# A change to a kernel

A Trainium2 kernel in raw Bass. Each change is traced through the code before it is run; then its result is given, and at the end why.

## The inputs

From the reference program:

~~~python
D_MODEL = 1024
BATCH = 1
SEQ = 512
DEPTH = 2
D_BRANCH = 512
M_HEADS = 4
M_HEAD_DIM = D_BRANCH // M_HEADS
M_CHUNK = 64
M_CONV = 4
R_BLOCKS = 8
R_BLOCK_DIM = D_BRANCH // R_BLOCKS
R_CONV = 4
R_C = 8.0
A_HEADS = 8
A_HEAD_DIM = D_BRANCH // A_HEADS
IDX_HEADS = 8
IDX_DIM = 64
TOPK_MAX = 256
Q_BLOCK = 128
ROPE_THETA = 10000.0
D_FF = 3 * D_MODEL
FFN_CONV = 3
EPS = 1e-6
IN_SPLITS = (
    2 * D_BRANCH,
    D_BRANCH,
    D_BRANCH,
    M_HEADS,
    M_HEADS,
    D_BRANCH,
    D_BRANCH,
    D_BRANCH,
    D_BRANCH,
    D_BRANCH,
    IDX_HEADS * IDX_DIM,
    IDX_DIM,
    IDX_HEADS,
    3 * D_MODEL,
)
N_IN = sum(IN_SPLITS)
CHUNK = 64
D_RWKV = D_MODEL // 2
HEAD_SIZE = 64
N_HEADS = D_RWKV // HEAD_SIZE
D_DECAY_LORA = max(32, int(round(1.8 * D_MODEL ** 0.5 / 32)) * 32)
D_AAA_LORA = max(32, int(round(1.8 * D_MODEL ** 0.5 / 32)) * 32)
D_MV_LORA = max(32, int(round(0.7 * D_MODEL ** 0.5 / 32)) * 32)
D_POOL = D_MODEL // 2
N_MOD = 6 * D_MODEL
def setup_inputs(seed=0):
    out = dict(first_inputs(seed))
    for name, value in second_inputs(seed + 1).items():
        if name != "x":
            out[name + "_2"] = value
    return out
def setup_inputs(seed=0):
    import zlib
    import numpy as np
    out = dict(_drawn_inputs(seed))
    spreads = {}
    factors = {'mlstm_conv_b': 5.5,
     'mlstm_i_bias': 64.0,
     'mlstm_norm': 5.305,
     'rglru_b_a': 44.713,
     'rglru_b_x': 23.775,
     'ffn_conv_b': 3.239,
     'norm_final': 2.729,
     'v_down_2': 2.987,
     'mu_v_2': 7.021,
     'w_up_2': 8.0,
     'a0_2': 8.0,
     'v0_2': 64.0,
     'v_up_2': 2.956,
     'k_k_2': 15.22,
     'k_a_2': 4.192,
     'lnx_g_2': 10.987,
     'lnx_b_2': 60.595,
     'pool_scale_2': 9.388,
     'norm_ffn': 4.118,
     'norm2_g_2': 3.491}
    for name, (base, spread) in spreads.items():
        noise = np.random.default_rng([zlib.crc32(name.encode()), seed]).standard_normal(out[name].shape)
        drawn = base * np.exp(spread * noise) if base else spread * noise
        out[name] = __import__('jax').numpy.asarray(drawn.astype(out[name].dtype))
    for name, factor in factors.items():
        out[name] = (out[name] * factor).astype(out[name].dtype)
    return out
~~~

## The kernel

This version passes the check below. Parts that the changes do not touch are left out, as marked.

~~~python
import math
from collections import namedtuple
from contextlib import ExitStack, contextmanager
import numpy as np
import concourse.bass as bass
from concourse import mybir
FP32 = mybir.dt.float32
FP32R = mybir.dt.float32r
ALU = mybir.AluOpType
ACT = mybir.ActivationFunctionType
AX = mybir.AxisListType
P = 128
# ... lines 13 to 17 left out
DB = 512
BT = DB // P
SLOT = 256
M_HEADS = 4
A_HEADS = 8
# ... lines 23 to 38 left out
def constants():
# ... lines 40 to 44 left out
    cols["ident"] = (p == c)
# ... lines 46 to 79 left out
    def sem(self, name):
        if name not in self.sems:
            if name not in self.idle and self.made < self.MOST:
                self.idle[name] = self.ctx.enter_context(self.nc.semaphore(name))
                self.made += 1
            self.sems[name] = self.idle.pop(name if name in self.idle else next(iter(self.idle)))
        if name not in self.used and not name.startswith(self.LASTING):
            self.used.append(name)
        return self.sems[name]
# ... lines 89 to 94 left out
        last = [n for n in nums if n + 1 not in nums]
# ... lines 96 to 108 left out
        self.core = core
# ... lines 110 to 142 left out
class Schedule:
# ... lines 144 to 152 left out
        self.end = u
# ... lines 154 to 174 left out
    def load(self, sp, names, more=True):
        at = [s.name for s in self.sections].index(names[0])
        secs = self.sections[at:at + len(names)]
        after = self.sections[at + len(names):at + len(names) + 1] if more else []
        for n, sec in enumerate(secs):
# ... lines 180 to 183 left out
            elif sec.pairs > 2:
# ... lines 185 to 193 left out
class Kernel:
    SQ, NTMP, RSTD, ROWS = 17, 12, 14, 27
    def __init__(self, tag, other=None, nc=None, ctx=None, const_dram=None):
        self.tag = tag
        if other is not None:
# ... lines 199 to 201 left out
            self.pad, self.ps, self.values = other.pad, other.ps, other.values
            return
        self.nc = nc
        self.core = core = Core(nc, ctx)
# ... lines 206 to 214 left out
        self.values = flat[:, 48 * S:52 * S + 16].rearrange("p (j h n) -> p j h n", j=4, h=4)
# ... lines 216 to 218 left out
        self.ps = ctx.enter_context(nc.psum_tensor("banks", [P, 8, S], FP32))
# ... lines 220 to 226 left out
    def c(self, name):
        a, b = CONST_COLS[name]
        return self.const[:, a:b]
# ... lines 230 to 238 left out
    def params(self, bank=5):
        nc, core, ps = self.nc, self.core, self.ps
# ... lines 241 to 253 left out
        def pe_part(pe):
            pe.wait_ge(came, 16 * n_dma)
            for b in (0, 1):
                last = nc.tensor.transpose(ps[:, bank, b * P:(b + 1) * P], self.rows[:, b, :], self.c("ident"))
# ... lines 258 to 270 left out
    def pe_feature(self, pe, u, spent=None, between=None, done=0):
        ring, hi, lo = self.ring, self.hi, self.lo
        for s in (0, 1):
# ... lines 274 to 276 left out
            for t in (0, 1):
                b = 2 * s + t
                if b < done:
                    continue
# ... lines 281 to 320 left out
        sem = self.core.sem
# ... lines 322 to 335 left out
    def six_dve(self, dve, n, j):
# ... lines 337 to 341 left out
        elif j == 1:
# ... lines 343 to 359 left out
    def spread_pe(self, pe, n, rstd, bank, wait=True):
        if wait:
            pe.wait_ge(n.rstd, 1)
        for t in range(ST):
            ins = self.nc.tensor.matmul(self.ps[:, bank, t * P:t * P + P], rstd[:, t:t + 1].to_broadcast([P, P]),
                                        self.c("ident"), start=True, stop=True)
# ... lines 366 to 376 left out
    def rstd_dve(self, dve, n):
# ... lines 378 to 381 left out
        self.nc.vector.reciprocal(r, r).then_inc(n.rstd, 1)
# ... lines 383 to 435 left out
    def tiles(self, a, n):
        return self.arena[:, a:a + n, :]
# ... lines 438 to 440 left out
    def tiles(self, a, n):
        return self.arena[:, a:a + n, :]
# ... lines 443 to 445 left out
    def merge(self, srcs, gate, acc_at, prod_at, out, first_bank=None, last_gates=None):
        nc, core, ring, ps, A = self.nc, self.core, self.ring, self.ps, self.arena
        u = self.u0["branch"]
        sem = core.sem
# ... lines 450 to 456 left out
        def act_part(act):
            for b in range(n_br):
# ... lines 459 to 461 left out
                if b or not first_made:
                    nc.scalar.activation(dst, self.tiles(srcs[b], 4), ACT.Copy).then_inc(y_hi, 1)
# ... lines 464 to 472 left out
        def pe_part(pe):
            for b in range(n_br):
# ... lines 475 to 478 left out
                for s in (0, 1):
# ... lines 480 to 482 left out
                    for t in range(4):
# ... lines 484 to 486 left out
                        elif first_made:
# ... lines 488 to 498 left out
        def dve_part(dve):
            def lo_of(b):
                dve.wait_ge(y_hi, b + 1 - first_made)
                hl = slice(4 * (b % 2), 4 * (b % 2) + 4)
                nc.vector.tensor_tensor(self.lo[:, hl, :], self.tiles(srcs[b], 4),
# ... lines 504 to 538 left out
class Outer:
    def __init__(self, k, tag, name, pairs, source, base=0, gate=None, first=2, cut=False):
# ... lines 541 to 546 left out
        self.order = [4, 5, 6, 7, 0, 1, 2, 3]
# ... lines 548 to 564 left out
    def slot_pe(self, pe, i, s, first):
# ... lines 566 to 571 left out
        for kk in range(width):
            op = self.base + 2 * s + kk
            for m in range(KD):
# ... lines 575 to 581 left out
                elif kk == width - 1 and m == KD - 1:
                    ins.then_inc(ring.done[s], 1)
    def last_pe(self, pe, between):
# ... lines 585 to 589 left out
        for n, m in enumerate(self.order):
            cols = slice(m * P, m * P + P)
            for kk in (0, 1):
# ... lines 593 to 597 left out
                elif n == KD - 1 and kk == 1:
                    ins.then_inc(ring.done[s], 1)
                elif kk == 1:
# ... lines 601 to 603 left out
        last = self.pairs - 1
# ... lines 605 to 645 left out
    def add_dve(self, dve, n):
        k, m = self.k, self.order[n]
# ... lines 648 to 663 left out
    def norm(self, gain, shift=None, both=False):
# ... lines 665 to 676 left out
        def act_part(act):
            self.act(act)
            k.schedule.hi(act, last_u, 0)
            for i in range(KD):
                k.square_act(act, n, i, self.order[i])
# ... lines 682 to 703 left out
    def norm_twice(self, nxt):
        k, n, last_u = self.k, self.n, self.u0 + self.pairs
        ps, nc = k.ps, k.nc
        r1, r12 = (k.token_cols(j) for j in (0, 1))
        roots = k.arena[:, k.RSTD, 0:2 * ST]
        def sums(pe, i):
            pe.wait_ge(n.squared, i + 1)
            k.sum_columns(pe, n, k.sq(i), nxt.sum_cols[:, self.order[i], :], i == 0, i == KD - 1).then_inc(n.summed, 1)
# ... lines 712 to 723 left out
        def act_part(act):
            self.act(act)
            k.schedule.hi(act, last_u, 0)
            for i in range(KD):
                k.square_act(act, n, i, self.order[i], pairs=False)
# ... lines 729 to 732 left out
        def dve_part(dve):
# ... lines 734 to 745 left out
            nc.vector.reciprocal(roots, roots).then_inc(n.rstd, 1)
# ... lines 747 to 756 left out
class First(Kernel):
    AQ, AK, AV, QI, KI, SC, YB, T = 0, 4, 8, 12, 16, 17, 21, 25
    conv_tiles = {'mconv': 8, 'rconv': 4}
    YA, YC = QI, AQ
# ... lines 761 to 801 left out
    def derive(self, dve):
        pass
# ... lines 804 to 831 left out
    def top_rounds(self, dve, qt, r0, r1):
        A, w, best = self.arena, (qt + 1) * P, self.small[:, 0:8]
        total = A[:, self.SC + qt, 0:w]
        left = A[:, self.SC, 2 * P:2 * P + w] if qt == 1 else A[:, self.AV + 2, 0:w]
        for r in range(r0, r1):
            src = total if r == 0 else left
# ... lines 838 to 841 left out
        if r1 == TOP_K // 8:
            self.nc.vector.tensor_scalar(total, left, TAKEN / 2, NEG, ALU.is_ge, ALU.mult)
    def branch_inputs(self, n, rope_dram, small_dram, before, after=None, raw=None):
        nc, core, ring, ps, A = self.nc, self.core, self.ring, self.ps, self.arena
        u, sem, pad = self.u0, core.sem, self.pad
# ... lines 847 to 849 left out
        relu = [A[:, self.AV, :], A[:, self.AV + 1, :]]
# ... lines 851 to 857 left out
        R0 = A[0:4, self.AV + 3, :]
# ... lines 859 to 864 left out
        wax = A[:, self.KI, :].rearrange("p (j m e) -> p j m e", m=2, j=BT)
# ... lines 866 to 885 left out
        cent, sq_ok, var_ok, std_ok, y_ok, yt, yt_used = (sem("centred"), sem("squared"), sem("var"), sem("std"),
# ... lines 887 to 919 left out
        def aw_pe(pe):
            pe.wait_ge(rows_ok, 1)
            for tt in range(ST):
                last = nc.tensor.transpose(ps[:, 6, 8 * tt:8 * tt + 8], aw_rows[:, tt * P:tt * P + P],
                                           self.c("ident")[64:72, 64:72])
            last.then_inc(aw_t, 1)
        def am_pe(pe):
            pe.wait_ge(am_rows, 1)
            for tt in range(ST):
                cols = slice(tt * P, tt * P + P)
                for i, r in ((0, R1), (4, R2)):
                    last = nc.tensor.transpose(ps[:, 6, tt * 8 + i:tt * 8 + i + 4], r[:, cols],
                                               self.c("ident")[0:4, 0:4])
            last.then_inc(am_t, 1)
        def index_pe(pe, qt, hs):
            w = (qt + 1) * P
            for h in hs:
                c = (ST - 1 - qt) * A_HEADS + h
# ... lines 938 to 941 left out
                if qt == ST - 1:
                    pe.wait_ge(turn_used, 4 + h // 2)
                rows = slice(64 * (h % 2), 64 * (h % 2) + 64)
                nc.tensor.matmul(ps[:, 4 + c % 2, 0:w], A[rows, self.QI + h // 2, qt * P:qt * P + P],
                                 A[rows, self.KI, 0:w], start=True, stop=True).then_inc(logits, 1)
        def score_pe(pe, h):
# ... lines 948 to 954 left out
            nc.tensor.matmul(ps[:, 7, :], self.c("ident")[0:4, h:h + 1].to_broadcast([4, P]), R0,
# ... lines 956 to 959 left out
        def value_pe(pe, h):
# ... lines 961 to 965 left out
            for tt in range(ST):
                for j in range(tt + 1):
                    lhs = prob[:, off[j] + (tt - j) * P:off[j] + (tt - j) * P + P]
                    last = nc.tensor.matmul(value_at[:, tt, 0:P + 1], lhs, self.values[:, j, h, :],
# ... lines 970 to 981 left out
        def turn_pe(pe, h):
            pe.wait_ge(y_ok, h + 1)
            if h < 2:
                pe.wait_ge(rl_ok, 8)
            elif h == 3:
                pe.wait_ge(yt_used, 2)
            for tt in range(ST):
                last = nc.tensor.transpose(ps[:, turn_bank[h], tt * P:tt * P + P], num[:, h * ST + tt, :],
                                           self.c("ident"))
            last.then_inc(yt, 1)
        def late_turns_pe(pe):
            turn_pe(pe, 2)
            turn_pe(pe, 3)
        def late_turns_dve(dve):
            for h in (3, 2):
                dve.wait_ge(yt, h + 1)
# ... lines 998 to 1000 left out
        def pe_part(pe):
# ... lines 1002 to 1054 left out
            self.token_half(pe, u["av"], 1, {1: lambda: turn_pe(pe, 0), 2: lambda: turn_pe(pe, 1)})
# ... lines 1056 to 1062 left out
        def index_act(act, qt, hs):
            w = (qt + 1) * P
            for h in hs:
                c = (ST - 1 - qt) * A_HEADS + h
# ... lines 1067 to 1108 left out
        def act_part(act):
# ... lines 1110 to 1159 left out
            for b in range(4):
                self.wait_tile(act, u["mv"], 3)
                nc.scalar.activation(self.values[:, b, :, 0:P], ps[:, b, :].rearrange("p (h d) -> p h d", h=4),
# ... lines 1163 to 1207 left out
            for h in (0, 1):
                act.wait_ge(yt, h + 1)
# ... lines 1210 to 1215 left out
            for b in range(4):
                self.wait_tile(act, u["av"], 3)
                nc.scalar.activation(A[:, self.AV + b, :], ps[:, b, :], ACT.Copy).then_inc(ring.bank_free[b], 1)
# ... lines 1219 to 1245 left out
        def index_weights_dve(dve):
            dve.wait_ge(aw_t, 1)
            ts_(gate_tm[:, :, 8:16], ps[:, 6, 0:32].rearrange("p (t c) -> p t c", t=ST), A_HEADS ** -0.5, None, ALU.mult)
            dve.drain()
        def index_sum(dve, qt, hs):
            w = (qt + 1) * P
            total = A[:, self.SC + qt, 0:w]
            for h in hs:
                c = (ST - 1 - qt) * A_HEADS + h
                g = gate_tm[:, qt, 8 + h:9 + h]
                dve.wait_ge(relu_ok, c + 1)
                if h == 0:
                    ts_(total, relu[c % 2][:, 0:w], g, None, ALU.mult).then_inc(relu_used, 1)
                else:
                    stt_(total, relu[c % 2][:, 0:w], g, total, ALU.mult, ALU.add).then_inc(relu_used, 1)
                dve.drain()
            if hs[-1] == A_HEADS - 1:
                diag = total[:, qt * P:qt * P + P]
# ... lines 1264 to 1290 left out
        def value_dve(dve, h):
            head = lambda v: v[:, 4 * h:4 * h + 4]
            blocks = lambda v: v.rearrange("p (t d) -> p t d", t=ST)
            wide = lambda v: head(v).unsqueeze(2).to_broadcast([P, ST, P])
# ... lines 1295 to 1304 left out
            nc.vector.reciprocal(head(rcp), head(rcp))
# ... lines 1306 to 1322 left out
        def lru_constants(dve):
# ... lines 1324 to 1328 left out
            nc.vector.reciprocal(p0, p0)
# ... lines 1330 to 1368 left out
        def dve_part(dve):
# ... lines 1370 to 1373 left out
            nc.vector.memset(self.values[:, :, :, P:P + 1], 1.0)
# ... lines 1375 to 1449 left out
            value_dve(dve, 2)
            lru_weight(dve, 2)
            self.top_rounds(dve, 2, 12, 16)
            gap_dve(dve, 3)
            self.schedule.lo(dve, u["mo"] + 1, 0)
            var_dve(dve, 2)
            prob_dve(dve, 3)
            lru_scan(dve, 2)
            lru_gate(dve, 1)
            lru_gate(dve, 2)
            self.top_rounds(dve, 1, 0, 4)
            self.schedule.lo(dve, u["mo"] + 1, 1)
            value_dve(dve, 3)
            lru_weight(dve, 3)
            var_dve(dve, 3)
            lru_scan(dve, 3)
            dve.wait_ge(std_ok, 1)
            nc.vector.reciprocal(stat, stat)
            dve.drain()
            dve.wait_ge(mo_ok, 1)
            for h in range(M_HEADS):
                y = A[:, self.MQ + h, :].rearrange("p (t d) -> p t d", t=ST)
                tt_(y, y, stat[:, 4 * h:4 * h + 4].unsqueeze(2).to_broadcast([P, ST, P]), ALU.mult)
                dve.drain()
                tt_(y, y, A[:, self.MO:self.MO + 4, h * P:h * P + P], ALU.mult).then_inc(y_ok, 1)
                if h == 0:
                    self.schedule.lo(dve, u["av"] + 1, 0)
            lru_gate(dve, 3)
            nc.vector.tensor_copy(A[:, self.SC, 0:P], self.c("causal_neg"))
            dve.drain()
        return Parts(sp_part, pe_part, act_part, dve_part)
    def gates_attention(self):
# ... lines 1482 to 1490 stand in the diff
        total = self.small[:, 66:98]
        SC = 64 ** -0.5
        order = [3, 2, 1, 0]
        gates_ok = sem("gates_ok")
        heads_pe, heads_dve, heads_used, heads_left = self.late_turns
        keys_ok, heads_turned = sem("turned_used"), sem("m_y_t")
        gate_out, spent, half_hi, half_lo = sem("gate_out"), sem("gate_spent"), sem("branch_half_hi"), sem("branch_half_lo")
        LEAD, HEAD_STEPS, TILE_STEPS = 4, 5, 6 * KD
        def gate_steps(pe, first, count):
            for q in range(first, first + count):
                i, rest = divmod(q, 4 * KD)
                b, k = divmod(rest, KD)
                s, t = divmod(b, 2)
                if k == 0 and t == 0:
                    pe.wait_ge(ring.split[s], u + i + 1)
                if k == 0:
                    pe.wait_ge(ring.bank_free[b], u + i)
                w = [v[:, s].rearrange("p (k n) -> p k n", k=KD)[:, k, t * P:t * P + P] for v in (ring.hi, ring.lo)]
                last = three_pass(nc, ps[:, b, :], w, (self.hi[:, k, :], self.lo[:, k, :]), k == 0, k == KD - 1)
                if k == KD - 1:
                    last.then_inc(ring.done[s] if t else ring.tile[s], 1)
                elif i == 5 and b == 3 and k in (1, 3):
                    last.then_inc(spent, 1)
        def gate_copies(dve, first, end):
            for q in range(first, end):
                i, b = divmod(q, 4)
                self.wait_tile(dve, u + i, b)
                if q < M_HEADS:
                    dve.wait_ge(heads_turned, q + 1)
                nc.vector.tensor_copy(A[:, self.GATES + q, :], ps[:, b, :]).then_inc(ring.bank_free[b], 1)
                dve.drain().then_inc(gate_out, 1)
        def steps(n0, h):
            return LEAD + n0 * TILE_STEPS + HEAD_STEPS * h
        def made(n0, h):
            return min(steps(n0, h), 4 * TILE_STEPS) // KD
        def slots_done(a, b):
            return [divmod(q, 2) for q in range(a // 2, b // 2)]
        def score_pe(pe, n0, p):
            qt, c = order[n0], n0 * A_HEADS + 2 * p
            n = (qt + 1) * P
            if c:
                pe.wait_ge(biased, c)
            for h in (2 * p, 2 * p + 1):
# ... lines 1534 to 1544 stand in the diff
            for h in range(A_HEADS):
                c = n0 * A_HEADS + h
                if h % 2 and h < A_HEADS - 1:
                    score_pe(pe, n0, (h + 1) // 2)
                pe.wait_ge(p_sum, c + 1)
                if h:
                    pe.wait_ge(pt_ok, c)
                elif n0:
                    pe.wait_ge(yt_ok, n0)
                else:
                    pe.wait_ge(heads_left, 1)
                for j in range(qt + 1):
                    last = nc.tensor.transpose(ps[:, 5, j * P:j * P + P], prob[c % 2][:, j * P:j * P + P],
# ... lines 1558 to 1583 stand in the diff
            for h in range(A_HEADS):
                c = n0 * A_HEADS + h
                act.wait_ge(negmax, c + 1)
                nc.scalar.activation(prob[c % 2][:, 0:n], prob[c % 2][:, 0:n], ACT.Exp, bias=mx[:, c % 2:c % 2 + 1],
# ... lines 1588 to 1594 stand in the diff
                for i, s in slots_done(made(n0, h - 1) if h else made(n0 - 1, A_HEADS) if n0 else 0, made(n0, h)):
                    self.schedule.hi(act, u + i + 1, s)
            a, b = made(n0 - 1, A_HEADS - 1) if n0 else 0, made(n0, A_HEADS - 1) if n0 < 3 else 24
            def sigmoid():
                act.wait_ge(gate_out, b)
                gates = self.tiles(self.GATES + a, b - a)
                return nc.scalar.activation(gates, gates, ACT.Sigmoid)
            if n0 < 3:
                sigmoid()
            for i, s in slots_done(made(n0, A_HEADS - 1), made(n0, A_HEADS)):
                self.schedule.hi(act, u + i + 1, s)
            if n0 == 3:
                act.wait_ge(heads_used, 2)
                act.wait_ge(heads_left, 2)
                for s in (0, 1):
                    act.wait_ge(spent, s + 1)
                    nc.scalar.activation(self.hi[:, 2 * s:2 * s + 2, :], self.tiles(self.YA + 2 * s, 2), ACT.Copy)\
                        .then_inc(half_hi, 1)
                for i, s in slots_done(made(n0, A_HEADS), 24):
                    self.schedule.hi(act, u + i + 1, s)
                sigmoid().then_inc(gates_ok, 1)
        def max_dve(dve, n0, h):
            qt, c = order[n0], n0 * A_HEADS + h
            n = (qt + 1) * P
            dve.wait_ge(att, c + 1)
            if c >= 2:
                dve.wait_ge(p_t, c - 1)
            nc.vector.tensor_tensor(prob[c % 2][:, 0:n], ps[:, 4 + 3 * (h % 2), 0:n], A[:, self.SC + qt, 0:n],
                                    ALU.add).then_inc(biased, 1)
            dve.drain()
            nc.vector.reduce_max(mx[:, c % 2:c % 2 + 1], prob[c % 2][:, 0:n], AX.X)
            dve.drain()
            nc.vector.tensor_scalar(mx[:, c % 2:c % 2 + 1], mx[:, c % 2:c % 2 + 1], -SC, None, ALU.mult)                .then_inc(negmax, 1)
        def copies(dve, q0, q1, s0, s1):
            gate_copies(dve, q0, q1)
            for i, s in slots_done(s0, s1):
                self.schedule.lo(dve, u + i + 1, s)
        def att_dve(dve, n0):
            qt = order[n0]
            behind = [made(n0 - 1, A_HEADS - 1), made(n0 - 1, A_HEADS)] if n0 else [0, 0]
            marks = behind + [made(n0, h) for h in range(A_HEADS)]
            if n0 == 0:
                max_dve(dve, 0, 0)
                heads_dve(dve)
            for h in range(1, A_HEADS):
                max_dve(dve, n0, h)
                if n0 == 0 and h == 2:
                    self.schedule.lo(dve, u, 1)
                if n0 == 0 and h > 1:
                    self.top_rounds(dve, 1, 2 * h, 2 * h + 2)
                    dve.drain()
# ... lines 1646 to 1658 stand in the diff
            if n0 == 3:
                for s in (0, 1):
                    dve.wait_ge(half_hi, s + 1)
                    nc.vector.tensor_tensor(self.lo[:, 2 * s:2 * s + 2, :], self.tiles(self.YA + 2 * s, 2),
# ... lines 1663 to 1669 stand in the diff
        def sp_part(sp):
            self.load(sp, ["gates"])
        def pe_part(pe):
            pe.wait_ge(keys_ok, 15)
            pe.wait_ge(heads_used, 2)
            score_pe(pe, 0, 0)
            heads_pe(pe)
            gate_steps(pe, 0, LEAD)
            for n0 in range(4):
                att_pe(pe, n0)
        def act_part(act):
            for n0 in range(4):
                att_act(act, n0)
        def dve_part(dve):
            for n0 in range(4):
                att_dve(dve, n0)
        return Parts(sp_part, pe_part, act_part, dve_part)
    def ffn_up(self, n, ada, mod_at, params, down):
        adav = ada.rearrange("(k p) n -> p k n", p=P)
        ada_w, acc, turned = self.tiles(0, KD), self.arena[:, 20, :], self.arena[:, 9, :]
        sums = self.arena[:, 8, 0:192]
        ada_in, ada_used, mod_ps, mod_ok = (self.core.sem("ada_in"), self.core.sem("ada_used"),
                                            self.core.sem("mod_ps"), self.core.sem("mod_ok"))
        mod_sums = self.core.sem("mod_sums")
        c_act = self.small[:, 184:192]
        nc, core, ring, ps, A = self.nc, self.core, self.ring, self.ps, self.arena
        u = self.u0["up"]
        sem = core.sem
        pad_zero, pad_ok, conv_ok, gelu_ok = sem("up_pad_zero"), sem("up_pad_ok"), sem("up_conv_ok"), sem("gelu_ok")
        spent = sem("act_spent")
        pad = self.pad
        g = [A[:, self.T, :], A[:, self.T + 1, :]]
        cb, cr, _ = self.param_at["fconv_w"]
# ... lines 1703 to 1776 left out
                nc.vector.tensor_tensor(dst, ps[:, 2 + t, :], g[t], ALU.mult).then_inc(ring.bank_free[2 + t], 1)
            with dve.Fori(0, LAST) as i:
                conv(i)
                self.schedule.lo(dve, i + (u + 1), 0)
                condition(i)
                for t in (0, 1):
                    product(i, t)
                self.schedule.lo(dve, i + (u + 1), 1)
            condition(LAST).then_inc(mod_sums, 1)
            conv(LAST)
            self.schedule.lo(dve, u + LAST + 1, 0)
            product(LAST, 0)
            for s in (0, 1):
                down.lo(dve, 0, s)
            product(LAST, 1)
            dve.wait_ge(mod_ps, 1)
            nc.vector.tensor_copy(mod_at, ps[:, 4, 0:48]).then_inc(mod_ok, 1)
            dve.drain()
            params.dve(dve)
            self.schedule.lo(dve, u + LAST + 1, 1)
        def bank_ready(pe, m):
            if m < 4:
                pe.wait_ge(ring.bank_free[m], u + LAST + 1)
            elif m == 4:
                pe.wait_ge(mod_ok, 1)
            elif m == 5:
                pe.wait_ge(params.cols_ok, 1)
        down.bank_ready = bank_ready
        return Parts(None, pe_part, act_part, dve_part)
    def front(self, nxt, ada, mod_at):
        A = self.arena
        out = Outer(self, "o_", "w_out", 2, lambda i, s: self.tiles(8 + 4 * i + 2 * s, 2), base=4)
        def first_bank(pe, m):
# ... lines 1810 to 1816 stand in the diff
        out.bank_ready = merge.bank_ready
        n1 = out.norm(lambda k: self.col("norm_ffn", k))
        def hidden(i, s):
            return A[:, bass.ds(i * 4 + (self.HID + 2 * s), 2), :]
        self.down = Outer(self, "d_", "down", 6, hidden, cut=True)
        params = nxt.params()
        up = self.ffn_up(out.n, ada, mod_at, params, self.down)
        early = self.down.early()
        def sp_part(sp):
            attention.sp(sp)
            self.load(sp, ["branch", "w_out"])
            params.sp(sp)
            self.load(sp, ["up", "down"], more=False)
        def pe_part(pe):
            attention.pe(pe)
            merge.pe(pe)
            n1.pe(pe)
            up.pe(pe)
            early.pe(pe)
        def act_part(act):
            attention.act(act)
            merge.act(act)
            n1.act(act)
            up.act(act)
            early.act(act)
        def dve_part(dve):
            attention.dve(dve)
            params.clear(dve)
            dve.sem_inc(self.core.sem("ada_used"), 1)
            merge.dve(dve)
            n1.dve(dve)
            up.dve(dve)
# ... lines 1849 to 1864 left out
class Second(Kernel):
    R, K, V, B, KK, G, GG, YB = 0, 4, 8, 12, 16, 20, 24, 28
# ... lines 1867 to 1939 left out
    def inputs(self, n, pool_w, lora_w, x_final, final_x=None):
        nc, core, ring, ps, A = self.nc, self.core, self.ring, self.ps, self.arena
        u = self.u0
        sem = core.sem
# ... lines 1944 to 1972 left out
        def sp_part(sp):
# ... lines 1974 to 1986 left out
            sp.dma_start(self.kept_pool, self.tiles(self.YB, 4)).then_inc(pool_kept, 16)
# ... lines 1988 to 2104 left out
    def prepare(self, v_first):
        nc, core, ring, ps, A = self.nc, self.core, self.ring, self.ps, self.arena
        u = self.u0["gates_b"]
        sem = core.sem
# ... lines 2109 to 2118 left out
        T = [A[:, self.TMP + j, :] for j in range(4)]
# ... lines 2120 to 2124 left out
        def sp_part(sp):
            if self.l == 0:
                sp.wait_ge(shift_ok, 17)
                sp.dma_start(v_first, self.tiles(self.V, 4)).then_inc(vf_in, 16)
            else:
                sp.dma_start(self.tiles(self.VF, 4), v_first).then_inc(vf_in, 16)
# ... lines 2131 to 2143 left out
        def pe_part(pe):
# ... lines 2145 to 2175 left out
            for g in range(4):
                if g == 0:
                    pe.wait_ge(gg, 4)
                elif g == 1 and self.l:
                    pe.wait_ge(vv, 4)
                elif g == 2:
                    pe.wait_ge(root, 4)
                elif g == 3:
# ... lines 2184 to 2226 left out
        def dve_part(dve):
# ... lines 2228 to 2231 left out
            for j in range(4):
# ... lines 2233 to 2260 left out
                nc.vector.reciprocal(T[2], T[2])
# ... lines 2262 to 2274 left out
                nc.vector.tensor_copy(egl[:, 8 * j:8 * j + 8].unsqueeze(2), e3[:, :, CH - 1:CH])
# ... lines 2276 to 2282 left out
    def turn_tokens(self, src, g, bank):
        for cc in (0, 1):
            for pr in range(NP):
                for h in (0, 1):
# ... lines 2287 to 2289 left out
                    last = self.nc.tensor.matmul(self.ps[q, bank, col:col + CH], self.arena[q, src + pr, tok:tok + CH],
                                                 self.c("ident")[q, q], start=True, stop=True)
        return last
    def scan(self):
        nc, core, ps, A = self.nc, self.core, self.ps, self.arena
        sem = core.sem
# ... lines 2296 to 2312 left out
        r_ps, r_ok, u_ps, u_ok, y_ps, s_ps, s_ok, y_used = (sem("rhs_ps"), sem("rhs_ok"), sem("u_ps"), sem("u_ok"),
                                                            sem("scan_y"), sem("state_ps"), sem("state_ok"),
                                                            sem("scan_y_read"))
        wide = lambda m: m.unsqueeze(1).to_broadcast([P, 8, CH])
# ... lines 2317 to 2326 left out
        def pe_part(pe):
# ... lines 2328 to 2417 left out
            for g in range(-1, 3):
# ... lines 2419 to 2424 left out
                for n in range(LAST + 1):
# ... lines 2426 to 2434 left out
                    elif n == 1:
# ... lines 2436 to 2439 left out
                    elif n == 2:
                        for pr in (2, 3):
                            last = output(g, 0, pr)
                        last.then_inc(y_ps, 1)
                    elif n == 4:
# ... lines 2445 to 2455 left out
                    elif n == 0:
                        solve(g, 0)
                    elif n == 1:
# ... lines 2459 to 2464 left out
                    elif n == 2:
# ... lines 2466 to 2469 left out
                    elif n == 3:
# ... lines 2471 to 2474 left out
                if g >= 0:
# ... lines 2476 to 2478 left out
                    last.then_inc(y_ps, 1)
# ... lines 2480 to 2496 left out
            last.then_inc(y_ps, 1)
# ... lines 2498 to 2510 left out
            last.then_inc(y_ps, 1)
            for last in gate:
                pass
            last.then_inc(self.ring.tile[0], 1)
        def act_part(act):
# ... lines 2516 to 2520 left out
            def keep_output(g, cc):
                act.wait_ge(y_ps, 2 * g + cc + 1)
# ... lines 2523 to 2547 left out
        def dve_part(dve):
# ... lines 2549 to 2552 left out
            four = lambda m: m.unsqueeze(1).unsqueeze(1).to_broadcast([P, 2, NP, CH])
# ... lines 2554 to 2569 left out
            def solution_mask(g):
                dve.wait_ge(a_ok, g + 1)
                for cc in (0, 1):
                    last = stt_(as3(half(PBT[g % 2], cc)), as3(ps[:, cc, 0:256]), -1.0,
                                self.c("upper_eq").unsqueeze(1).to_broadcast([P, NP, CH]), ALU.mult, ALU.mult)
                last.then_inc(pb_ok, 1)
            def next_state(c):
# ... lines 2577 to 2580 left out
                tt_(as3(new), as3(new), egl[:, :, c:c + 1].to_broadcast([P, NP, CH]), ALU.mult).then_inc(s_ok, 1)
            units = lambda v, n: v.rearrange("p (u a b) -> p u a b", u=NP, b=2 * LEVELS[n])
            def w_mask(k, n, cc):
                level = left_blocks(self.c(f"level{LEVELS[n]}"), n).unsqueeze(1)\
                    .to_broadcast([P, NP, CH // 2 // LEVELS[n], LEVELS[n]])
# ... lines 2586 to 2601 left out
            for g in range(-1, 3):
# ... lines 2603 to 2606 left out
                for n in range(LAST):
                    if g > 0 and n == 0:
                        output_mask(g)
                    elif g < 0 and n == 0:
                        key_mask(0)
                    elif g < 0 and n == 1:
                        output_mask(0)
                    elif g >= 0 and n == 1:
                        next_state(2 * g)
                    elif n == 3 and k < 3:
# ... lines 2617 to 2634 left out
            dve.wait_ge(y_ps, 6)
# ... lines 2636 to 2639 left out
    def mixed(self):
        nc, core, ring, ps, A = self.nc, self.core, self.ring, self.ps, self.arena
        u = self.u0["gates_a"] + 1
        sem = core.sem
        cent, sq_ok, var_ok, root, y_ok, yt, y_out = (sem("centred"), sem("sq_tm"), sem("var"), sem("std"),
                                                      sem("y_tm"), sem("y_t"), sem("y_affine"))
        spent, half_hi, half_lo, pool_in = sem("gate_spent"), sem("branch_half_hi"), sem("branch_half_lo"), sem("pool_in")
        y = self.tiles(self.KB_TM, 4).rearrange("p g (u n) -> p (g u) n", n=CH)
        sq = self.tiles(self.V_TM, 4).rearrange("p g (u n) -> p (g u) n", n=CH)
        stat = self.small[:, 32:64]
        wide = lambda v: v.unsqueeze(2).to_broadcast([P, 32, CH])
        y_read, keys_read = sem("scan_y_read"), sem("rhs_ps")
        def sp_part(sp):
            sp.wait_ge(keys_read, NCH)
            sp.wait_ge(sem("pool_kept"), 16)
            sp.dma_start(self.tiles(self.KK, 4), self.kept_pool).then_inc(pool_in, 16)
        def pe_part(pe):
            pe.wait_ge(y_read, NCH)
            self.pe_feature(pe, u, spent, done=1)
            pe.wait_ge(y_ok, 1)
            for pr in range(NP):
                for c in range(NCH):
                    for h in (0, 1):
                        q = self.halves(h)
                        col = ((c % 2) * NP + pr) * CH
                        last = nc.tensor.matmul(ps[q, 4 + pr, c * CH:c * CH + CH],
                                                A[q, self.KB_TM + c // 2, col:col + CH],
                                                self.c("ident")[q, q], start=True, stop=True)
                last.then_inc(yt, 1)
# ... lines 2669 to 2671 left out
        def act_part(act):
# ... lines 2673 to 2681 left out
            for s in (0, 1):
                act.wait_ge(spent, s + 1)
                nc.scalar.activation(self.hi[:, 2 * s:2 * s + 2, :], self.tiles(self.KK + 2 * s, 2), ACT.Copy)\
# ... lines 2685 to 2687 left out
            for pr in range(NP):
                act.wait_ge(yt, pr + 1)
# ... lines 2690 to 2692 left out
        def dve_part(dve):
# ... lines 2694 to 2705 left out
            nc.vector.reciprocal(stat, stat)
            dve.drain()
            tt_(y, y, wide(stat), ALU.mult).then_inc(y_ok, 1)
            self.schedule.lo(dve, u + 1, 0)
            for s in (0, 1):
                dve.wait_ge(half_hi, s + 1)
                nc.vector.tensor_tensor(self.lo[:, 2 * s:2 * s + 2, :], self.tiles(self.KK + 2 * s, 2),
# ... lines 2713 to 2722 left out
    def gate_up(self, n, params, down):
        nc, core, ring, ps, A = self.nc, self.core, self.ring, self.ps, self.arena
# ... lines 2725 to 2770 left out
        def bank_ready(pe, m):
            if m < 4:
                pe.wait_ge(ring.bank_free[m], u + LAST + 1)
            elif m == 5 and params:
# ... lines 2775 to 2777 left out
    def output(self, down, out):
        nc, core, ps, A = self.nc, self.core, self.ps, self.arena
        sem = core.sem
# ... lines 2781 to 2784 left out
        total = A[:, self.RSTD, :]
        rstd = self.small[:, 0:ST]
        y = A[:, 0:8, :].rearrange("p (t k) n -> p t (k n)", t=ST)
        down.order = list(range(KD))
# ... lines 2789 to 2795 left out
        def turn(pe, m, ts):
            for t in ts:
                last = nc.tensor.transpose(ps[:, m // 4 * 4 + t, m % 4 * P:m % 4 * P + P],
                                           self.x[:, m, t * P:t * P + P], self.c("ident"))
            return last
        def pe_part(pe):
# ... lines 2802 to 2814 left out
            for t in range(ST):
                last = nc.tensor.matmul(ps[:, 7, t:t + 1], total[:, t * P:t * P + P], self.c("ones")[:, 0:1],
# ... lines 2817 to 2837 left out
        def dve_part(dve):
            down.dve(dve)
            def total_of(m):
                dve.wait_ge(sq_ok, m + 1)
                if m == 0:
                    i = nc.vector.tensor_copy(total, self.sq(0))
                else:
                    dve.drain()
                    i = nc.vector.tensor_tensor(total, total, self.sq(m % 2), ALU.add)
# ... lines 2847 to 2855 left out
            nc.vector.reciprocal(rstd, rstd)
# ... lines 2857 to 2863 left out
    def front(self, nxt, out_dram=None):
        out = Outer(self, "o_", "w_out", 2, lambda i, s: self.tiles(8 + 4 * i + 2 * s, 2),
                    gate=lambda m: self.mod[:, 16 + m:17 + m])
        mixed = self.mixed()
        merge = self.merge([self.KK, self.R], lambda b, m: self.gate_tile(8 * b + m), 8, 44, out,
                           first_bank=lambda pe, m: pe.wait_ge(self.core.sem("y_affine"), m - 3))
# ... lines 2870 to 2873 left out
        def hidden(i, s):
            if isinstance(i, int) and i == 0:
                return self.tiles(self.HID + s, 1)
# ... lines 2877 to 2881 left out
        after = self.down.early() if nxt else self.output(self.down, out_dram)
# ... lines 2883 to 2999 left out
        core = f[0].core
# ... lines 3001 to 3010 left out
def opening(k, x_dram, pos_dram, c_dram, const_dram, rope_scratch, small_dram):
    nc, core, ps, A = k.nc, k.core, k.ps, k.arena
# ... lines 3013 to 3038 left out
    ident_end, freq_at = CONST_COLS["ident"][1], CONST_COLS["freq"][0]
# ... lines 3040 to 3043 left out
    def raw_pe(pe, tiles, banks):
        pe.wait_ge(const_in, 16)
        for m, b in zip(tiles, banks):
            for tt in range(ST):
                last = nc.tensor.transpose(ps[:, b, tt * P:tt * P + P], xt[:, tt, m * P:m * P + P], k.c("ident"))
            last.then_inc(raw_t, 1)
    def raw_act(act, tiles, banks):
        for m, b in zip(tiles, banks):
            act.wait_ge(raw_t, m + 1)
            nc.scalar.activation(k.x[:, m, :], ps[:, b, :], ACT.Copy).then_inc(n.x, 1)
    def raw_dve(dve, tiles, banks):
        for m, b in zip(tiles, banks):
# ... lines 3056 to 3071 left out
    def pe_part(pe):
        pe.wait_ge(ident_in, 16)
        pe.wait_ge(c_in, 16)
        nc.tensor.transpose(ps[:, 0, 0:8], c_rows, k.c("ident")[0:8, 0:8]).then_inc(c_t, 1)
# ... lines 3076 to 3116 left out
    def dve_part(dve):
        ts_, tt_, stt_ = nc.vector.tensor_scalar, nc.vector.tensor_tensor, nc.vector.scalar_tensor_tensor
        def diagonal(t):
# ... lines 3120 to 3123 left out
            nc.vector.reciprocal(r, r)
            dve.drain()
            ts_(diag[:, t, :], k.c("ident"), r, None, ALU.mult).then_inc(diag_ok, 1)
# ... lines 3127 to 3192 left out
~~~

## The check

Each version is built for the chip and then run in the instruction-level simulator with its race detector on. The run must end, and the outputs must be finite and agree with the reference within bounds. A version can fail by a data race, a semaphore race, a deadlock, NaN or inf, wrong values, a read of memory that it has not written, or a refusal by the build. The simulator fills memory that was never written with NaN and refuses most reads of bytes that still belong to an earlier tile.

## Change 1, to the kernel above

~~~diff
--- before.py
+++ after.py
@@ -1482,9 +1482,9 @@
         nc, core, ring, ps, A = self.nc, self.core, self.ring, self.ps, self.arena
         u = self.u0["gates"]
         sem = core.sem
-        att, biased, negmax, p_sum, p_t, pt_ok, pt_used, y_ps, y_ok, yt, yt_ok = (
+        att, biased, negmax, p_sum, p_t, pt_ok, pt_used, y_left, y_ok, yt, yt_ok = (
             sem("att"), sem("att_biased"), sem("neg_max"), sem("probs"), sem("probs_t"), sem("probs_t_ok"),
-            sem("pv_done"), sem("y_ps"), sem("y_tm"), sem("y_t"), sem("y_t_used"))
+            sem("pv_done"), sem("y_left"), sem("y_tm"), sem("y_t"), sem("y_t_used"))
         prob = [A[:, self.T, :], A[:, self.T + 1, :]]
         prob_t = [A[:, self.T + 2, :], A[:, self.KI, :]]
         mx = self.small[:, 64:66]
@@ -1534,11 +1534,12 @@
                 r = slice(64 * (h % 2), 64 * (h % 2) + 64)
                 nc.tensor.matmul(ps[:, 4 + 3 * (h % 2), 0:n], A[r, self.AQ + h // 2, qt * P:qt * P + P],
                                  A[r, self.AK + h // 2, 0:n], start=True, stop=True).then_inc(att, 1)
-        def turn_pe(pe, n0):
+        def shares_pe(pe, n0):
             pe.wait_ge(y_ok, n0 + 1)
-            for j in range(BT):
-                last = nc.tensor.transpose(ps[:, 5, j * P:j * P + P], A[:, self.SC + order[n0], j * P:j * P + P],
-                                           self.c("ident"))
+            for p in range(BT):
+                c = n0 * A_HEADS + 2 * p
+                share = total[:, c:c + 2].unsqueeze(2).to_broadcast([P, 2, 64])
+                last = nc.tensor.matmul(ps[:, 5, p * P:p * P + P], share, self.c("ident"), start=True, stop=True)
             last.then_inc(yt, 1)
         def att_pe(pe, n0):
             qt = order[n0]
@@ -1558,26 +1559,39 @@
                                                self.c("ident"))
                 last.then_inc(p_t, 1)
                 gate_steps(pe, steps(n0, h), HEAD_STEPS)
+                if h % 2 == 0:
+                    continue
                 pe.wait_ge(pt_ok, c + 1)
-                if c == 0:
+                if h > 1:
+                    pass
+                elif n0:
+                    pe.wait_ge(y_left, n0)
+                else:
                     pe.wait_ge(heads_left, 2)
+                out = ps[:, 6, (h // 2) * P:(h // 2) * P + P]
                 for j in range(qt + 1):
-                    last = nc.tensor.matmul(ps[:, 6, h * 64:h * 64 + 64], prob_t[c % 2][:, j * P:j * P + P],
-                                            A[:, self.AV + j, h * 64:h * 64 + 64], start=(j == 0),
-                                            stop=(j == qt))
+                    for e in (0, 1):
+                        values = A[:, self.AV + j, (h - 1 + e) * 64:(h + e) * 64]
+                        last = nc.tensor.matmul(out[64 * e:64 * e + 64, :], values, prob_t[e][:, j * P:j * P + P],
+                                                start=(j == 0), stop=(j == qt))
                 last.then_inc(pt_used, 1)
             tail = steps(n0, A_HEADS)
             if n0 < 3:
                 score_pe(pe, n0 + 1, 0)
             gate_steps(pe, tail, 4)
-            turn_pe(pe, n0)
+            shares_pe(pe, n0)
             if n0 < 3:
                 gate_steps(pe, tail + 4, 4)
-        def turn_dve(dve, n0):
+        def shares_dve(dve, n0):
+            dve.wait_ge(yt, n0 + 1)
+            nc.vector.tensor_copy(A[:, self.SC + order[n0], :], ps[:, 5, :]).then_inc(yt_ok, 1)
+        def outputs_dve(dve, n0):
             qt = order[n0]
-            dve.wait_ge(yt, n0 + 1)
-            nc.vector.tensor_copy(A[:, self.YC:self.YC + 4, qt * P:qt * P + P],
-                                  ps[:, 5, :].rearrange("p (j t) -> p j t", j=BT)).then_inc(yt_ok, 1)
+            tiles = lambda v: v.rearrange("p (j t) -> p j t", j=BT)
+            dve.wait_ge(pt_used, (n0 + 1) * BT)
+            dve.drain()
+            nc.vector.tensor_tensor(A[:, self.YC:self.YC + 4, qt * P:qt * P + P], tiles(ps[:, 6, :]),
+                                    tiles(A[:, self.SC + qt, :]), ALU.mult).then_inc(y_left, 1)
         def att_act(act, n0):
             qt = order[n0]
             n = (qt + 1) * P
@@ -1588,7 +1602,7 @@
                                      scale=SC, accum_out=total[:, c:c + 1]).then_inc(p_sum, 1)
                 act.wait_ge(p_t, c + 1)
                 if c >= 2:
-                    act.wait_ge(pt_used, c - 1)
+                    act.wait_ge(pt_used, c // 2)
                 nc.scalar.activation(prob_t[c % 2][:, 0:n], ps[:, 5, 0:n], ACT.Copy).then_inc(pt_ok, 1)
                 if c == 0:
                     self.schedule.hi(act, u, 1)
@@ -1646,13 +1660,9 @@
                 copies(dve, marks[h], marks[h + 1], marks[h - 1], marks[h])
             copies(dve, marks[A_HEADS], marks[A_HEADS + 1], marks[A_HEADS - 1], marks[A_HEADS + 1])
             a, b = made(n0, A_HEADS - 1), made(n0, A_HEADS)
-            dve.wait_ge(pt_used, n0 * A_HEADS + A_HEADS)
+            dve.wait_ge(p_sum, (n0 + 1) * A_HEADS)
             tot = total[:, n0 * A_HEADS:(n0 + 1) * A_HEADS]
-            nc.vector.reciprocal(tot, tot)
-            dve.drain()
-            nc.vector.tensor_tensor(A[:, self.SC + qt, :].rearrange("p (h d) -> p h d", h=A_HEADS),
-                                    ps[:, 6, :].rearrange("p (h d) -> p h d", h=A_HEADS),
-                                    tot.unsqueeze(2).to_broadcast([P, A_HEADS, 64]), ALU.mult).then_inc(y_ok, 1)
+            nc.vector.reciprocal(tot, tot).then_inc(y_ok, 1)
             if n0 < 3:
                 max_dve(dve, n0 + 1, 0)
             gate_copies(dve, a, b)
@@ -1663,7 +1673,8 @@
                                             self.hi[:, 2 * s:2 * s + 2, :].bitcast(FP32), ALU.subtract)\
                         .then_inc(half_lo, 1)
                 gate_copies(dve, b, 24)
-            turn_dve(dve, n0)
+            shares_dve(dve, n0)
+            outputs_dve(dve, n0)
             if n0 == 3:
                 for i, s in slots_done(a, 24):
                     self.schedule.lo(dve, u + i + 1, s)
@@ -1810,7 +1821,7 @@
             if m == 5:
                 pe.wait_ge(self.core.sem("y_t_used"), 4)
             elif m == 6:
-                pe.wait_ge(self.core.sem("y_tm"), 4)
+                pe.wait_ge(self.core.sem("y_left"), 4)
         attention = self.gates_attention()
         merge = self.merge([self.YA, self.YB, self.YC], lambda b, m: A[:, self.GATES + 8 * b + m, :], 8, self.T, out,
                            first_bank=first_bank, last_gates=lambda dve: dve.wait_ge(self.core.sem("gates_ok"), 1))
~~~

### Trace

1. Hunks in order.
 - Semaphores: the name `y_ps` gives way to `y_left`.
 - `turn_pe` becomes `shares_pe`: four matmuls from `total` into bank 5.
 - `att_pe`: PV runs once per head pair into bank 6 with features on partitions, and `pt_used` steps once per pair.
 - `turn_dve` becomes `shares_dve` (bank 5 to tile SC+qt) and `outputs_dve` (bank 6 times SC+qt into YC, increments `y_left`).
 - `att_act`: the wait on `pt_used` becomes `c // 2`.
 - `att_dve`: waits on `p_sum`, and a bare reciprocal increments `y_ok`.
 - Tail of `att_dve`: two calls instead of one.
 - `front`: bank 6 waits for `y_left` 4 instead of `y_tm` 4.

2. Semaphore names. `y_left` has one printed incrementer, `outputs_dve`, four times in all. PE waits for it at n0 = 1, 2, 3 and at 4 in `first_bank`. `y_tm` is still incremented four times, by the reciprocal. Whether some unseen line also uses the name `y_left` (`heads_left` comes from `self.late_turns`) cannot be read here. No printed line does.

3. Shape and meaning of shares. `total[:, c:c + 2]` is [128, 2] with tokens on partitions. Broadcast to [128, 2, 64] it is a stationary operand of K=128, M=128. Against the identity, out[64e+d, n] = total[n, c+e]. With c = 8*n0+2p the largest read is 24+6+1 = 31, and `small[:, 66:98]` has 32 columns. The output is 128 fp32 columns per p, 512 in all, exactly bank 5. Each matmul is its own start/stop group, so a later start clearing the bank's bits harms nothing. Zero-step stationary operands appear in `spread_pe`, though 2-D there. This one has two free dimensions, which fits the operand form of step/count pairs on one partition.

4. PV orientation. At h=1: e=0 takes value columns 0:64 (head 0) and `prob_t[0]`; e=1 takes 64:128 (head 1) and `prob_t[1]`. At h=7: 384:448 and 448:512. Since 8*n0 is even, c%2 equals h%2, so even heads sit in `prob_t[0]`. lhsT [keys, 64] and rhs [keys, 128 queries] give [64 features, 128 queries], placed at partitions 64e and columns p*128. That is YC's layout: tile p, partition 64e+d, token column. The share tile has the same layout, so the product is the normalised output.

5. Do the two interleaved groups spoil each other's bits? For qt=3, j runs 0..3 with e=0 and e=1 alternating, and both start at j=0. The Trainium skill's PSUM page makes a clear cover the bank times the written quadrants. Partitions 0-63 are quadrants 0 and 1, and 64-127 are 2 and 3, so the e=1 start leaves e=0's bits alone. A later pair's start clears bits of finished pairs but not their data, and those are never accumulated again. The column tile starts at 64, a legal start. For qt=0 a single j has start and stop together.

6. `prob_t` reuse. ACT at c=2 waits for `pt_used` 1, and PE supplies it in h=1 before it needs c=2's copy. At c=3 it again waits for 1, covering pair 0's read of `prob_t[1]`. At c=8 and 9 it waits for 4, the last pair of n0=0. At c=31 it waits for 15, pair (28,29), the previous reader of `prob_t[1]`. The increment is on the last matmul, and matmuls complete in program order, so it covers both halves. Reads precede overwrites everywhere.

7. Does skipping PV on even h lose a guard on bank 5? After h=0, PE's next transpose into bank 5 is at h=1, behind `pe.wait_ge(pt_ok, c)` with c=1. At h=7, `pt_ok` reaches 8 before PV, so `shares_pe` follows ACT's last read. For n0=1, h=0 waits for `yt_ok` 1, which follows the share copy's read. Bank 5 is guarded in both directions.

8. Bank 6. The first write of each block is at h=1. It waits for `heads_left` 2 at n0=0, else for `y_left` n0; h=3,5,7 pass through. `outputs_dve` reads after `pt_used` 4, 8, 12, 16. PE can reach n0=1, h=0 meanwhile, but touches only bank 5, banks 0-3 and scores. Different banks do not collide.

9. Moving `heads_left` 2 from c=0 to h=1 lets `score_pe(0,1)`, the second transpose and five gate steps come earlier. The score waits for `biased` 2 and the transpose for `p_sum` 2. Both rest on `max_dve(dve, 0, 1)`, issued after `heads_dve` on the strictly FIFO VectorE. `negmax` 2 follows that function's drains, so the late turns have finished before ACT writes `prob_t[1]` (tile KI). The gate steps, 9 to 13, use bank 1 behind `bank_free`. The turn banks of heads 2 and 3 are in left-out lines.

10. Reciprocal. `p_sum` 8 means all eight accumulator outputs are present. PE waits for `y_ok` n0+1, attached to the reciprocal itself. ACT's next block writes other columns of `total`. The old read of `tot` by a following DVE operation is gone, so its removed drain leaves nothing stale.

11. `shares_dve` then `outputs_dve`: the copy writes SC+qt and the product reads it on the same engine, which the Trainium skill's VectorE page calls unsafe bare. Between them stands `dve.drain()`. The product has one PSUM input and one SBUF input, which is legal. SC+qt was last read as the mask in `max_dve(n0, 7)`; the prefetched `max_dve(n0 + 1, 0)` reads SC+order[n0+1], another tile. `top_rounds(1)` uses SC and SC+1 during n0=0, while n0=0's share goes to SC+3.

12. YC is AQ. The product overwrites columns of block qt after `pt_used` shows all eight heads done, hence all of this block's scores. `score_pe(n0+1, 0)` reads a different column block. No overlap follows.

13. Deadlock. DVE order at the block end: `p_sum` 8, reciprocal, `max_dve(n0+1,0)`, gate copies, `yt`, `pt_used`. PE order: PV of h=7, `score_pe(n0+1,0)`, four gate steps, shares, four more, h=0, h=1 behind `y_left`. The score needs `biased` 8, already given. `gate_copies(a, b)` at n0=0 goes to made = 44//8 = 5 tiles, and step 44 is reached before the tail. At n0=3 the steps end at 188+4 = 192, all 24 tiles, before shares, while DVE copies to 24 before waiting for `yt`. ACT needs neither `yt` nor `y_left`. No cycle closes.

14. Merge. YC's final write now signals `y_left` 4, not `y_t_used` 4. PE waits for it at m == 6. ACT's wait for branch 2 is left out in `merge`. The `b % 2` half it fills is shared with branch 0, whose PE work includes m=6, so a reuse wait would carry the order. `y_left` 4 covers both the bank 6 read and the write of YC.

15. Weighing: no fault was found. The riskiest new access is the interleaved pair PV into bank 6, closed by the quadrant split of `out[64 * e:64 * e + 64, :]` and by `pe.wait_ge(y_left, n0)`. What remains is the unseen merge wait, the name pool and the builder's view of the 3-D stationary operand. The forecast is a pass.

Verdict before the run: it passes the check (chance of passing: 86 in 100).

### Result

The version was refused by the build.

~~~text
AssertionError: matmul: the stationary operand (lhsT) lowers to [[300, 128], [1, 2], [0, 64]], which must be a [K, M] pattern with exactly one free dimension (got 3 dims including the partition dim); slice or rearrange lhsT so its free dims merge (the compiler back end: "RHS AP can only have one free dimension")
  line 1842, in pe_part: attention.pe(pe)
  line 1690, in pe_part: att_pe(pe, n0)
  line 1582, in att_pe: shares_pe(pe, n0)
  line 1542, in shares_pe: last = nc.tensor.matmul(ps[:, 5, p * P:p * P + P], share, self.c("ident"), start=True, stop=True)
~~~

## Trying a fix

The build reports that a stationary operand lowers to `[[300, 128], [1, 2], [0, 64]]`. The first pair is the partition dimension, 128 rows of `self.small`. The other two are free dimensions: a step of 1 over the two columns of `total[:, c:c + 2]`, and a step of 0 over 64 repeats. They cannot merge, and a matmul accepts exactly one free dimension there. The change set this off with `share` in `shares_pe`. Step 3 looked at this operand and accepted it, and step 15 left it as a remaining risk. A repair can supply one repeated column per matmul, shape [128, 64], and put head e on partitions 64e to 64e+63. Splitting at the matmul needs no extra tile or copy. The PV operand `values` is one plain run of 64 columns, and the other printed broadcast operands have one free dimension, so nothing else needs mending.

~~~diff
--- before.py
+++ after.py
@@ -1539,6 +1539,8 @@
             for p in range(BT):
                 c = n0 * A_HEADS + 2 * p
-                share = total[:, c:c + 2].unsqueeze(2).to_broadcast([P, 2, 64])
-                last = nc.tensor.matmul(ps[:, 5, p * P:p * P + P], share, self.c("ident"), start=True, stop=True)
+                for e in (0, 1):
+                    share = total[:, c + e:c + e + 1].to_broadcast([P, 64])
+                    last = nc.tensor.matmul(ps[64 * e:64 * e + 64, 5, p * P:p * P + P], share, self.c("ident"),
+                                            start=True, stop=True)
             last.then_inc(yt, 1)
         def att_pe(pe, n0):
~~~

Each operand now has a single free dimension, as in `spread_pe`. The eight matmuls fill all 128 partitions and 512 columns of bank 5, and each is its own start/stop group, so no start disturbs unfinished sums. `yt` still steps once, on the last matmul, so the counts stay. The first build stopped here, so later faults may have been hidden: likeliest is the unseen wait in `merge` before YC is read. That leaves moderate risk, and a pass is expected. Chance of passing: 85 in 100.

The patched version passed the check.

The run confirms that the split operand builds and that the rest of the change passes; the patched version was not run on a chip. The patch cures the fault for the check and gives up only the count of four matmuls per block for eight. Two texts need care. "the other printed broadcast operands have one free dimension" holds for stationary operands alone: `to_broadcast([P, ST, P])` has two, on VectorE. The wait in `merge` was a guess at left-out lines, and no fault showed there.

## Why change 1 failed

The rule that decides the case comes from the build's message: a stationary operand is a [K, M] pattern whose free dims must merge into one. Two neighbouring free dims with counts above 1 merge only when the outer step equals the inner step times the inner count. Here that product is 0 * 64 = 0, while the outer step is 1. Before the change, `turn_pe` transposed plain column slices of a tile, so no such operand arose.

On a chip. The build refuses this version, so no program exists and nothing reaches a chip.

The trace in hindsight. Step 3 reached the right line and closed it wrongly: "This one has two free dimensions, which fits the operand form of step/count pairs on one partition." It took the general form of several step/count pairs to hold for a matmul's stationary operand. The same step had noted that the precedent in `spread_pe` is "2-D there" and did not pursue the difference.

The printed code gave a warning: the `values` and `A[r, ...]` slices and the broadcast `self.c("ident")[0:4, h:h + 1].to_broadcast([4, P])` each have one free run, and none has steps 1 and 0 together. That pattern alone proves no rule, but it made the new shape the thing to settle.

Steps 4 and 5 hold: the patched version passed with the pair PV unchanged. Step 15 named the 3-D stationary operand as a remaining risk, yet forecast a pass.

To carry over. When a change builds a new view for a matmul's stationary operand, for example with `unsqueeze` and `to_broadcast`, write out its step/count pairs and check that the free dims merge into one; a step-1 dim over a step-0 dim, both with counts above 1, does not.
